# A change to a kernel

A Trainium2 kernel in Tile for eight cores. Each change is traced through the code before it is run; then its result is given, and at the end why.

## The reference

~~~python
import jax, jax.numpy as jnp
from jax import lax
import numpy as np
D_MODEL = 2048
BATCH = 1
SEQ = 256
DEPTH = 1
N_ATTN_HEADS = 8
ATTN_HEAD_DIM = 128
ATTN_WIDTH = N_ATTN_HEADS * ATTN_HEAD_DIM
Q_BLOCK = 128
LRU_WIDTH = D_MODEL // 2
LRU_BLOCKS = 8
LRU_BLOCK = LRU_WIDTH // LRU_BLOCKS
CONV_WIDTH = 4
LRU_C = 8.0
D_FF = ((8 * D_MODEL // 3 + 255) // 256) * 256
N_MOD = 9
EPS = 1e-6
IN_WIDTHS = (ATTN_WIDTH, ATTN_WIDTH, ATTN_WIDTH, LRU_WIDTH, LRU_WIDTH, D_MODEL, D_MODEL)
IN_TOTAL = sum(IN_WIDTHS)
IN_SPLITS = tuple(int(s) for s in np.cumsum(IN_WIDTHS)[:-1])
kernel_name = "hybrid_stickbreak_rglru_macaron_adaln"
def rms_norm(x, g):
    xf = x.astype(jnp.float32)
    y = xf * lax.rsqrt(jnp.mean(xf * xf, axis=-1, keepdims=True) + EPS)
    return (y * g.astype(jnp.float32)).astype(x.dtype)
def modulate(x, shift, scale):
    return x * (1.0 + scale[:, None, :]) + shift[:, None, :]
def swiglu(x, w_in, w_out):
    gate, up = jnp.split(x @ w_in, 2, axis=-1)
    return (jax.nn.silu(gate) * up) @ w_out
def causal_depthwise_conv(x, w, b):
    y = lax.conv_general_dilated(
        x, w[:, None, :].astype(x.dtype), window_strides=(1,),
        padding=[(CONV_WIDTH - 1, 0)],
        dimension_numbers=("NWC", "WIO", "NWC"),
        feature_group_count=x.shape[-1])
    return y + b
def stick_breaking_attention(q, k, v):
    S = q.shape[2]
    scale = ATTN_HEAD_DIM ** -0.5
    outs = []
    for blk in range(S // Q_BLOCK):
        q0 = blk * Q_BLOCK
        n_keys = q0 + Q_BLOCK
        qb = q[:, :, q0:n_keys]
        kb = k[:, :, :n_keys]
        vb = v[:, :, :n_keys]
        z = jnp.einsum("bhqd,bhkd->bhqk", qb, kb).astype(jnp.float32) * scale
        t_idx = q0 + jnp.arange(Q_BLOCK)[:, None]
        s_idx = jnp.arange(n_keys)[None, :]
        before = s_idx < t_idx
        log_keep = jnp.where(before, jax.nn.log_sigmoid(-z), 0.0)
        rev = lax.cumsum(log_keep, axis=3, reverse=True)
        between = jnp.concatenate([rev[..., 1:], jnp.zeros_like(rev[..., :1])], axis=-1)
        w = jnp.where(before, jnp.exp(jax.nn.log_sigmoid(z) + between), 0.0)
        outs.append(jnp.einsum("bhqk,bhkd->bhqd", w.astype(vb.dtype), vb))
    return jnp.concatenate(outs, axis=2)
def rg_lru(x, w_r, b_r, w_i, b_i, lam):
    B, S, C = x.shape
    xb = x.reshape(B, S, LRU_BLOCKS, LRU_BLOCK)
    r = jax.nn.sigmoid(jnp.einsum("bsnc,ncd->bsnd", xb, w_r).reshape(B, S, C) + b_r)
    i = jax.nn.sigmoid(jnp.einsum("bsnc,ncd->bsnd", xb, w_i).reshape(B, S, C) + b_i)
    log_a = -LRU_C * r.astype(jnp.float32) * jax.nn.softplus(-lam.astype(jnp.float32))
    a = jnp.exp(log_a)
    u = jnp.sqrt(-jnp.expm1(2.0 * log_a)) * (i * x).astype(jnp.float32)
    def combine(left, right):
        a_l, b_l = left
        a_r, b_r2 = right
        return a_l * a_r, a_r * b_l + b_r2
    _, h = lax.associative_scan(combine, (a, u), axis=1)
    return h.astype(x.dtype)
def hybrid_mixer(h, w_in, conv_w, conv_b, w_r, b_r, w_i, b_i, lam, w_br_attn, w_br_lru, w_out):
    B, S, _ = h.shape
    q, k, v, xr, gr, g_attn, g_lru = jnp.split(h @ w_in, IN_SPLITS, axis=-1)
    def heads(t):
        return t.reshape(B, S, N_ATTN_HEADS, ATTN_HEAD_DIM).transpose(0, 2, 1, 3)
    y_attn = stick_breaking_attention(heads(q), heads(k), heads(v))
    y_attn = y_attn.transpose(0, 2, 1, 3).reshape(B, S, ATTN_WIDTH)
    xr = causal_depthwise_conv(xr, conv_w, conv_b)
    y_lru = rg_lru(xr, w_r, b_r, w_i, b_i, lam) * jax.nn.gelu(gr)
    merged = (jax.nn.sigmoid(g_attn) * (y_attn @ w_br_attn)
              + jax.nn.sigmoid(g_lru) * (y_lru @ w_br_lru))
    return merged @ w_out
def setup_float32(seed: int = 0) -> dict:
    key = jax.random.key(0)
    ks = jax.random.split(key, 24)
    f32 = jnp.float32
    def nrm(k, shape, std):
        return jax.random.normal(k, shape, f32) * std
    u = jax.random.uniform(ks[13], (DEPTH, LRU_WIDTH), f32, 0.9, 0.999)
    a0 = u ** (1.0 / LRU_C)
    lam = jnp.log(a0) - jnp.log1p(-a0)
    return {
        "x": nrm(ks[0], (BATCH, SEQ, D_MODEL), 1.0),
        "c": nrm(ks[1], (BATCH, D_MODEL), 1.0),
        "w_ada": nrm(ks[2], (DEPTH, D_MODEL, N_MOD * D_MODEL), 0.5 * D_MODEL ** -0.5),
        "b_ada": nrm(ks[3], (DEPTH, N_MOD * D_MODEL), 0.01),
        "norm_ffn1": 1.0 + nrm(ks[4], (DEPTH, D_MODEL), 0.01),
        "w_ffn1_in": nrm(ks[5], (DEPTH, D_MODEL, 2 * D_FF), D_MODEL ** -0.5),
        "w_ffn1_out": nrm(ks[6], (DEPTH, D_FF, D_MODEL), D_FF ** -0.5),
        "norm_mix": 1.0 + nrm(ks[7], (DEPTH, D_MODEL), 0.01),
        "w_in": nrm(ks[8], (DEPTH, D_MODEL, IN_TOTAL), D_MODEL ** -0.5),
        "conv_w": nrm(ks[9], (DEPTH, CONV_WIDTH, LRU_WIDTH), CONV_WIDTH ** -0.5),
        "conv_b": nrm(ks[10], (DEPTH, LRU_WIDTH), 0.01),
        "w_rg_gate": nrm(ks[11], (DEPTH, LRU_BLOCKS, LRU_BLOCK, LRU_BLOCK), LRU_BLOCK ** -0.5),
        "b_rg_gate": nrm(ks[12], (DEPTH, LRU_WIDTH), 0.01),
        "w_in_gate": nrm(ks[14], (DEPTH, LRU_BLOCKS, LRU_BLOCK, LRU_BLOCK), LRU_BLOCK ** -0.5),
        "b_in_gate": nrm(ks[15], (DEPTH, LRU_WIDTH), 0.01),
        "lru_lambda": lam,
        "w_branch_attn": nrm(ks[16], (DEPTH, ATTN_WIDTH, D_MODEL), ATTN_WIDTH ** -0.5),
        "w_branch_lru": nrm(ks[17], (DEPTH, LRU_WIDTH, D_MODEL), LRU_WIDTH ** -0.5),
        "w_out": nrm(ks[18], (DEPTH, D_MODEL, D_MODEL), D_MODEL ** -0.5),
        "norm_ffn2": 1.0 + nrm(ks[19], (DEPTH, D_MODEL), 0.01),
        "w_ffn2_in": nrm(ks[20], (DEPTH, D_MODEL, 2 * D_FF), D_MODEL ** -0.5),
        "w_ffn2_out": nrm(ks[21], (DEPTH, D_FF, D_MODEL), D_FF ** -0.5),
        "norm_final": 1.0 + nrm(ks[22], (D_MODEL,), 0.01),
    }
def reference_float32(x, c, w_ada, b_ada, norm_ffn1, w_ffn1_in, w_ffn1_out, norm_mix, w_in,
              conv_w, conv_b, w_rg_gate, b_rg_gate, w_in_gate, b_in_gate, lru_lambda,
              w_branch_attn, w_branch_lru, w_out, norm_ffn2, w_ffn2_in, w_ffn2_out,
              norm_final):
    h = x
    c_act = jax.nn.silu(c)
    for l in range(DEPTH):
        mod = c_act @ w_ada[l] + b_ada[l]
        sh1, sc1, g1, sh2, sc2, g2, sh3, sc3, g3 = jnp.split(mod, N_MOD, axis=-1)
        y = modulate(rms_norm(h, norm_ffn1[l]), sh1, sc1)
        h = h + 0.5 * g1[:, None, :] * swiglu(y, w_ffn1_in[l], w_ffn1_out[l])
        y = modulate(rms_norm(h, norm_mix[l]), sh2, sc2)
        h = h + g2[:, None, :] * hybrid_mixer(
            y, w_in[l], conv_w[l], conv_b[l], w_rg_gate[l], b_rg_gate[l],
            w_in_gate[l], b_in_gate[l], lru_lambda[l],
            w_branch_attn[l], w_branch_lru[l], w_out[l])
        y = modulate(rms_norm(h, norm_ffn2[l]), sh3, sc3)
        h = h + 0.5 * g3[:, None, :] * swiglu(y, w_ffn2_in[l], w_ffn2_out[l])
    return rms_norm(h, norm_final)
_drawn_inputs = setup_float32
def setup_float32(seed=0):
    import zlib
    import numpy as np
    out = dict(_drawn_inputs(seed))
    spreads = {}
    factors = {'b_ada': 5.525,
     'norm_ffn1': 8.0,
     'norm_mix': 8.0,
     'conv_b': 8.0,
     'w_rg_gate': 2.8,
     'b_rg_gate': 64.0,
     'b_in_gate': 59.212,
     'norm_ffn2': 56.606,
     'norm_final': 31.828}
    for name, (base, spread) in spreads.items():
        noise = np.random.default_rng([zlib.crc32(name.encode()), seed]).standard_normal(out[name].shape)
        drawn = base * np.exp(spread * noise) if base else spread * noise
        out[name] = __import__('jax').numpy.asarray(drawn.astype(out[name].dtype))
    for name, factor in factors.items():
        out[name] = (out[name] * factor).astype(out[name].dtype)
    return out
def setup_inputs():
    return {k: jnp.asarray(v).astype(jnp.bfloat16) for k, v in setup_float32(0).items()}
def reference(**inputs):
    out = reference_float32(**{k: v.astype(jnp.float32) for k, v in inputs.items()})
    return jax.tree.map(lambda v: v.astype(jnp.bfloat16), out)
~~~

## The kernel

This version passes the check below. Parts that the changes do not touch are left out, as marked.

~~~python
from concourse import mybir
import concourse.bass as bass
from concourse.masks import make_lower_triangular, make_upper_triangular
F32 = mybir.dt.float32
BF = mybir.dt.bfloat16
U16 = mybir.dt.uint16
ALU = mybir.AluOpType
ACT = mybir.ActivationFunctionType
ET = mybir.EngineType
D = 2048
NT = 256
DFF = 5632
FC = 704
# ... lines 14 to 20 stand in the diff
    nc = tc.nc
    V, S, T, G, SP = nc.vector, nc.scalar, nc.tensor, nc.gpsimd, nc.sync
    pid = SP.partition_id()
# ... lines 24 to 53 stand in the diff
        wp = es.enter_context(tc.tile_pool(name="wp", bufs=1))
        acc = es.enter_context(tc.tile_pool(name="acc", bufs=6, space=bass.MemoryType.PSUM))
        mis = es.enter_context(tc.tile_pool(name="mis", bufs=2, space=bass.MemoryType.PSUM))
        es.enter_context(tc.manual_schedule(engines={ET.PE, ET.SP, ET.Pool, ET.Activation, ET.DVE}))
        def sb(name, shape, dt=F32, tag=None, bufs=1):
            if tag is None:
                return pool.tile(shape, dt, name=name)
            return pool.tile(shape, dt, name=name, tag=tag, bufs=bufs)
        def w8(name, shape):
            return wp.tile(shape, BF, name=name, tag="w8", bufs=4)
        def wslot(name, shape, tag, dt=BF):
            return wp.tile(shape, dt, name=name, tag=tag, bufs={"finA": 4, "finB": 4, "fout": 6, "wa": 6}[tag])
        def pacc(name, shape=(128, 512), dt=F32):
            return acc.tile(list(shape), dt, name=name, tag="acc", bufs=6)
        def pmis(name, shape=(128, 512), dt=F32):
            return mis.tile(list(shape), dt, name=name, tag="mis", bufs=2)
        shg = [sb(f"shg{i}", [128, 8, 2], BF) for i in range(3)]
        ey = [sb(f"ey{t}", [128, 8, 272], BF) for t in range(2)]
        rv = [sb(f"rv{t}", [128, 8, 256], BF) for t in range(2)]
        ya, yl = rv
        em = [sb(f"em{t}", [128, 8, 256], BF) for t in range(2)]
        hx = [sb(f"hx{t}", [128, 8, 256], BF) for t in range(2)]
        hg = rv + em + hx
# ... lines 77 to 83 left out
        def xchg(dst, src, repeat=None, rearrange=None):
            s = cc.sems[next(semi)]
            if repeat:
                inc = cc.remote_dma_broadcast_einops(dst, src, remote_sem=s, repeat=repeat)
            else:
                inc = cc.remote_dma_broadcast_einops(dst, src, remote_sem=s, rearrange=rearrange)
            cc.wait_inc(s, inc, acquire=[dst])
        AG = "R p f -> S p R f"
        A2A = "R p S f -> S p R f"
        vcc = sb("vcc", [16, 128], BF)
        SP.dma_start(out=vcc[:], in_=ins["c"][0].rearrange("(k d) -> k d", d=128))
        vb = sb("vb", [20, 128], BF)
        S.dma_start(out=vb[0:18, :], in_=ins["b_ada"][0].rearrange("(m d) -> m d", d=D)[:, bass.ds(pida * 256, 256)].rearrange("m (t d) -> m t d", t=2))
        S.dma_start(out=vb[18:20, :], in_=ins["norm_ffn1"][0][bass.ds(pida * 256, 256)].rearrange("(t d) -> t d", t=2))
        vr = sb("vr", [14, 128], BF)
        def sload(out, in_):
            small.append(lambda: SP.dma_start(out=out, in_=in_))
        for i, n in enumerate(["norm_mix", "norm_ffn2"]):
            sload(vr[2 * i:2 * i + 2, :], ins[n][0][bass.ds(pid * 256, 256)].rearrange("(t d) -> t d", t=2))
        sload(vr[4:6, :], ins["norm_final"][bass.ds(pid * 256, 256)].rearrange("(t d) -> t d", t=2))
        sload(vr[6:10, :], ins["conv_w"][0][:, bass.ds(pid * 128, 128)])
# ... lines 105 to 154 stand in the diff
        G.affine_select(out=identf[:], in_=identf[:], compare_op=ALU.is_equal, fill=0.0, base=0, pattern=[[-1, 128]], channel_multiplier=1)
        ltri = sb("ltri", [128, 128])
        make_lower_triangular(nc, ltri[:], -1.0, diag=True)
        negm = sb("negm", [128, 128], BF)
        make_lower_triangular(nc, negm[:], -1e30, diag=True)
        mhalf = sb("mhalf", [128, 2])
        V.memset(mhalf[:], -0.5)
        nonesf = sb("nonesf", [128, 128])
# ... lines 163 to 173 left out
        T.transpose(pv[:, 0:16], vcc[:], ident[0:16, 0:16])
        vT = sb("vT", [128, 64])
        cf = sb("cf", [128, 16])
        S.activation(cf[:], pv[:, 0:16], ACT.Silu)
        cact = sb("cact", [128, 16, 2], BF)
        V.tensor_copy(cact[:, :, 0], cf[:])
        V.tensor_sub(cact[:, :, 1], cf[:], cact[:, :, 0])
        def bada(m):
            return vT[:, 16 + 2 * m:18 + 2 * m]
        mods = sb("mods", [128, 18])
        def ada(m):
# ... lines 185 to 191 stand in the diff
        dg = sb("dg", [128, 2, 128])
        rstd = sb("rstd", [128, 256])
        def expand(cols, out, name):
            for u in range(2):
                V.tensor_scalar(out=dg[:, u, :], in0=identf[:], scalar1=cols[:, u:u + 1], scalar2=None, op0=ALU.mult)
            ps = pmis(name, (128, 256))
# ... lines 198 to 228 stand in the diff
        T.transpose(pv[:, 16:36], vb[:], ident[0:20, 0:20])
        V.tensor_copy(vT[:, 16:36], pv[:, 16:36])
        pxo = pmis("pxo", [128, 2, 256], BF)
        for t in range(2):
            for u in range(2):
                T.transpose(pxo[:, t, u * 128:(u + 1) * 128], xo[:, u, t * 128:(t + 1) * 128], ident[:])
        xTo = sb("xTo", [128, 2, 256], BF)
        S.copy(xTo[:], pxo[:])
        ada(1)
        a1 = sb("a1", [128, 2])
        V.scalar_tensor_tensor(out=a1[:], in0=mods[:, 2:4], scalar=1.0, in1=vT[:, 34:36], op0=ALU.add, op1=ALU.mult)
        pst = pacc("pstx", (128, 2))
        for t in range(2):
# ... lines 242 to 255 stand in the diff
            for p in range(0, n, 2):
                seq += [(i, a) for i in range(16 - tail, 16) for a in range(p, min(n, p + 2))]
            for i, a in seq:
                if mid and i == 13:
                    mid()
# ... lines 261 to 267 stand in the diff
            S.copy(b2[:, 2 * j + 1:2 * j + 2], psu[:, 256:257])
            ug = pool.tile([128, 256], F32, name=f"f2g{j}", tag="unsc", bufs=4)
            V.tensor_mul(ug[:], psg[:, 0:256], rstd[:])
            s = sil[j % 3]
            S.activation(s[:], ug[:], ACT.Silu, bias=b2[:, 2 * j:2 * j + 1])
# ... lines 273 to 286 stand in the diff
                    sent(j)
# ... lines 288 to 300 stand in the diff
            S.activation(sil[2][64:128, :], um[0:64, :], ACT.Silu, bias=b2[0:64, 10:11])
# ... lines 302 to 339 stand in the diff
        S.activation(spl[:, 0:1], vT[:, 63:64], ACT.Softplus, scale=-1.0)
        V.tensor_scalar(out=spl[:, 1:2], in0=spl[:, 0:1], scalar1=-4.0, scalar2=None, op0=ALU.mult)
        V.tensor_scalar(out=spl[:, 2:3], in0=spl[:, 0:1], scalar1=4.0, scalar2=None, op0=ALU.mult)
# ... lines 343 to 391 stand in the diff
            S.mul(bq[:, n:n + 1], pq[n][:, 256:257], sc)
            u = pool.tile([128, 256], F32, name=f"un{n}", tag="unsc", bufs=4)
            V.tensor_mul(u[:], pq[n][:, 0:256], rstd[:])
            return u
        def qkv_evac(n):
            sc = SCALE if n == 0 else 1.0
            u = unscale(n, sc)
            o = sb(f"qkv{n}", [128, 256], BF)
            S.activation(o[:], u[:], ACT.Identity, bias=bq[:, n:n + 1], scale=sc)
            return o
        tg = [sb(f"tg{n}", [128, 256], tag="tsig", bufs=4) for n in range(4)]
        def gate_evac(n):
            u = unscale(5 + n, 0.5)
# ... lines 405 to 413 stand in the diff
        u = unscale(3)
        S.activation(xrp[:, 3:259], u[:], ACT.Identity, bias=bq[:, 3:4])
        pz = pacc("pz", (128, 384))
        T.matmul(pz[:, 0:256], lhsT=kT[:, 0:128], rhs=qT[:], start=True, stop=False, skip_group_check=True)
        T.matmul(pz[:, 256:384], lhsT=kT[:, 128:256], rhs=qT[:, 128:256], start=False, stop=False, skip_group_check=True)
        T.matmul(pz[:, 0:128], lhsT=ident[:], rhs=negm[:], start=False, stop=False, skip_group_check=True)
        T.matmul(pz[:, 256:384], lhsT=ident[:], rhs=negm[:], start=False, stop=False, skip_group_check=True)
        spz = sb("spz", [128, 3, 128])
        S.activation(spz[:].rearrange("p a b -> p (a b)"), pz[:], ACT.Softplus)
        S.activation(warm[:], mhalf[:], ACT.Exp)
        xc = sb("xc", [128, 256])
        V.tensor_scalar(out=xc[:], in0=xrp[:, 0:256], scalar1=vT[:, 56:57], scalar2=vT[:, 60:61], op0=ALU.mult, op1=ALU.add)
        for j in range(1, 3):
            V.scalar_tensor_tensor(out=xc[:], in0=xrp[:, j:j + 256], scalar=vT[:, 56 + j:57 + j], in1=xc[:], op0=ALU.mult, op1=ALU.add)
        xcb = sb("xcb", [128, 256], BF)
        V.scalar_tensor_tensor(out=xcb[:], in0=xrp[:, 3:259], scalar=vT[:, 59:60], in1=xc[:], op0=ALU.mult, op1=ALU.add)
        mix_mm(4, (0, 1))
        ug = unscale(4)
        gx = sb("gx", [128, 256], tag="tlru", bufs=6)
        V.tensor_scalar(out=gx[:], in0=ug[:], scalar1=bq[:, 4:5], scalar2=None, op0=ALU.add)
        g2t = sb("g2t", [128, 256], tag="tlru", bufs=6)
        G.tensor_mul(g2t[:], gx[:], gx[:])
# ... lines 436 to 446 stand in the diff
        aa = sb("aa", [128, 256], tag="tlru", bufs=6)
# ... lines 448 to 453 stand in the diff
        wz = sb("wz", [128, 384], BF)
        S.activation(wz[:], pz[:], ACT.Exp)
        S.activation(g2t[:], g2t[:], ACT.Tanh, scale=0.7978845608028654)
        pvt = pmis("pvt", [128, 2, 128], BF)
        for b in range(2):
            T.transpose(pvt[:, b, :], vTt[:, b * 128:(b + 1) * 128], ident[:])
        vtok = sb("vtok", [128, 2, 128], BF)
        V.tensor_copy(vtok[:], pvt[:])
        V.scalar_tensor_tensor(out=xc[:], in0=gts[1][:], scalar=1.0, in1=xc[:], op0=ALU.add, op1=ALU.mult)
        t1 = sb("t1", [128, 256], tag="tlru", bufs=6)
        V.tensor_mul(t1[:], aa[:], aa[:])
        V.scalar_tensor_tensor(out=t1[:], in0=t1[:], scalar=1.0, in1=th[:], op0=ALU.add, op1=ALU.mult)
        S.activation(t1[:], t1[:], ACT.Sqrt)
        mix_mm(5, (0, 1))
        pya = pmis("pya", (128, 256))
        T.matmul(pya[:], lhsT=vtok[:, 0, :], rhs=wz[:, 0:256], start=True, stop=False, skip_group_check=True)
        T.matmul(pya[:, 128:256], lhsT=vtok[:, 1, :], rhs=wz[:, 256:384], start=False, stop=True, skip_group_check=True)
        yao = sb("yao", [128, 256], BF)
        V.tensor_copy(yao[:], pya[:])
        xchg(ya[:], yao[:], repeat=AG)
        S.activation(warm[:], mhalf[:], ACT.Silu)
        V.tensor_mul(xc[:], xc[:], t1[:])
        hl = sb("hl", [128, 256], tag="tlru", bufs=6)
# ... lines 477 to 484 stand in the diff
            gate_evac(n)
        mg = [sb(f"mg{t}", [128, 256], BF) for t in range(2)]
# ... lines 487 to 493 stand in the diff
        ada(5)
        g2h = sb("g2h", [128, 2])
# ... lines 496 to 534 stand in the diff
                ph = pmis("ph", (128, 2, 256))
                for u in range(2):
# ... lines 537 to 549 stand in the diff
                if u == 0 and k == 2:
# ... lines 551 to 578 stand in the diff
~~~

## The check

Each version is built for the chip and then run in the instruction-level simulator with its race detector on. The run must end, and the outputs must be finite and agree with the reference within bounds. A version can fail by a data race, a semaphore race, a deadlock, NaN or inf, wrong values, a read of memory that it has not written, or a refusal by the build. The simulator fills memory that was never written with NaN and refuses most reads of bytes that still belong to an earlier tile. Tile gives a tile its slot at its first write; tiles of one tag take their slots in the order in which the code first writes them, while other ready work may be reordered; a deadlock over slots is found when the kernel is built.

## Change 1, to the kernel above

~~~diff
--- before.py
+++ after.py
@@ -14,7 +14,7 @@
 EPS = 1e-6
 GROUP = [list(range(8))]
 SCALE = 128 ** -0.5
-LIMIT = 1000000
+WINDOW = 2.7
 def input_shard_spec():
     return {}
 def kernel(tc, ins, outs):
@@ -24,30 +24,57 @@
     pida = S.partition_id()
     wdmas = []
     small = []
-    def wload(out, in_):
-        n = 2
-        for e in in_.shape:
-            n *= e
-        if n > 300000:
-            h = in_.shape[1] // 2
-            ix = (slice(None),) * (len(in_.shape) - 2)
-            wload(out[(slice(None), slice(0, h)) + ix], in_[(slice(None), slice(0, h)) + ix])
-            wload(out[(slice(None), slice(h, 2 * h)) + ix], in_[(slice(None), slice(h, 2 * h)) + ix])
-            return
+    tiles = {}
+    stream = []
+    state = {"hold": None}
+    def issue(out, in_, cost):
         d = SP.dma_start(out=out, in_=in_)
+        def after(dep, why):
+            tc.add_manual_dep(d.ins, dep.ins.name, mybir.DependencyInfo(mybir.DependencyClass.Sync, mybir.DependencyReason.DATA), reason=why)
         tot = 0
-        for dep, nb in reversed(wdmas):
-            tot += nb
-            if tot >= LIMIT:
-                tc.add_manual_dep(
-                    d.ins, dep.ins.name,
-                    mybir.DependencyInfo(mybir.DependencyClass.Sync, mybir.DependencyReason.DATA),
-                    reason="load window",
-                )
+        for dep, c in reversed(wdmas):
+            tot += c
+            if tot >= WINDOW:
+                after(dep, "load window")
                 break
-        wdmas.append((d, n))
+        if state["hold"] is not None:
+            after(state["hold"], "exchange first")
+            state["hold"] = None
+        wdmas.append((d, cost))
         if small and len(wdmas) % 2 == 0 and len(wdmas) > 12:
             small.pop(0)()
+    def wload(key, alloc, parts):
+        def pieces(out, in_):
+            n = 2
+            for e in in_.shape:
+                n *= e
+            if n > 300000:
+                h = in_.shape[1] // 2
+                ix = (slice(None),) * (len(in_.shape) - 2)
+                return pieces(out[(slice(None), slice(0, h)) + ix], in_[(slice(None), slice(0, h)) + ix]) + pieces(
+                    out[(slice(None), slice(h, 2 * h)) + ix], in_[(slice(None), slice(h, 2 * h)) + ix])
+            return [(out, in_, n / 330e3 * (2 if in_.shape[-1] < 256 else 1))]
+        def start():
+            tiles[key] = alloc()
+            ps = [p for o, i in parts(tiles[key]) for p in pieces(o, i)]
+            stream[0:1] = [(key, lambda p=p: issue(*p), p[2]) for p in ps]
+        stream.append((key, None, start))
+    def step():
+        if stream[0][1] is None:
+            stream[0][2]()
+        key, fn, c = stream.pop(0)
+        fn()
+        return c
+    def feed(us):
+        t = 0.0
+        while stream and t < us:
+            t += step()
+    def hold(ins):
+        state["hold"] = ins
+    def get(key):
+        while any(e[0] == key for e in stream):
+            step()
+        return tiles[key]
     from contextlib import ExitStack
     with ExitStack() as es:
         pool = es.enter_context(tc.tile_pool(name="sb", bufs=1))
@@ -105,50 +132,62 @@
         for i, n in enumerate(["conv_b", "b_rg_gate", "b_in_gate", "lru_lambda"]):
             sload(vr[10 + i:11 + i, :], ins[n][:, bass.ds(pid * 128, 128)])
         wada = ins["w_ada"][0].rearrange("(k p) c -> p k c", p=128)
-        adat = {}
         def load_ada(m):
-            ts = []
             for hf in range(2):
-                t = wslot(f"ada{m}{hf}", [128, 8, 256], "wa")
-                wload(t[:], wada[:, hf * 8:hf * 8 + 8, bass.ds(pid * 256 + m * D, 256)])
-                ts.append(t)
-            adat[m] = ts
+                wload(("ada", m, hf), lambda: wslot(f"ada{m}{hf}", [128, 8, 256], "wa"),
+                      lambda t, hf=hf: [(t[:], wada[:, hf * 8:hf * 8 + 8, bass.ds(pid * 256 + m * D, 256)])])
+        def load_in(which):
+            wi = ins[f"w_{which}_in"][0].rearrange("(k p) c -> p k c", p=128)
+            for i in range(4):
+                ks = slice(4 * i, 4 * i + 4)
+                wload((which, "a", i), lambda i=i: wslot(f"{which}a{i}", [128, 4, 768], "finA"),
+                      lambda t, ks=ks: [(t[:, h:h + 2, g * 384:(g + 1) * 384], wi[:, ks.start + h:ks.start + h + 2, bass.ds(pid * FC + g * DFF, 384)]) for h in (0, 2) for g in range(2)])
+            for i in range(4):
+                ks = slice(4 * i, 4 * i + 4)
+                wload((which, "b", i), lambda i=i: wslot(f"{which}b{i}", [128, 4, 640], "finB"),
+                      lambda t, ks=ks: [
+                          (t[:, :, 0:320], wi[:, ks, bass.ds(pid * FC + 384, 320)]),
+                          (t[:, :, 384:640], wi[:, ks, bass.ds(pid * FC + DFF + 384, 256)]),
+                          (t[:, :, 320:384], wi[:, ks, bass.ds(pid * FC + DFF + 640, 64)])])
+        def in_lhs(which, k, g, j):
+            t = get((which, "a" if j < 3 else "b", k // 4))
+            c0 = g * 384 + j * 128 if j < 3 else {(0, 3): 0, (0, 4): 128, (2, 5): 256, (1, 3): 384, (1, 4): 512}[(g, j)]
+            return t[:, k % 4, c0:c0 + 128]
         xsrc = ins["x"][0].rearrange("(u p) d -> p u d", p=128)
-        xo = sb("xo", [128, 2, 256], BF)
-        wload(xo[:], xsrc[:, :, bass.ds(pid * 256, 256)])
+        win = ins["w_in"][0].rearrange("(k p) c -> p k c", p=128)
+        wload("xo", lambda: sb("xo", [128, 2, 256], BF), lambda t: [(t[:], xsrc[:, :, bass.ds(pid * 256, 256)])])
         load_ada(1)
         load_ada(0)
-        def load_in(which):
-            wi = ins[f"w_{which}_in"][0].rearrange("(k p) c -> p k c", p=128)
-            fa, fb = [], []
-            for i in range(4):
-                t = wslot(f"{which}a{i}", [128, 4, 768], "finA")
-                for g in range(2):
-                    wload(t[:, :, g * 384:(g + 1) * 384], wi[:, 4 * i:4 * i + 4, bass.ds(pid * FC + g * DFF, 384)])
-                fa.append(t)
-            for i in range(4):
-                t = wslot(f"{which}b{i}", [128, 4, 640], "finB")
-                ks = slice(4 * i, 4 * i + 4)
-                wload(t[:, :, 0:320], wi[:, ks, bass.ds(pid * FC + 384, 320)])
-                wload(t[:, :, 384:640], wi[:, ks, bass.ds(pid * FC + DFF + 384, 256)])
-                wload(t[:, :, 320:384], wi[:, ks, bass.ds(pid * FC + DFF + 640, 64)])
-                fb.append(t)
-            return fa, fb
-        def load_out(which):
-            wo = ins[f"w_{which}_out"][0]
-            fo = []
-            for i in range(6):
-                t = wslot(f"{which}o{i}", [128, D], "fout")
-                if i < 5:
-                    wload(t[:], wo[bass.ds(pid * FC + i * 128, 128), :])
-                else:
-                    wload(t[64:128, :], wo[bass.ds(pid * FC + 640, 64), :])
-                fo.append(t)
-            return fo
-        def in_lhs(fa, fb, k, g, j):
-            t = (fa if j < 3 else fb)[k // 4]
-            c0 = g * 384 + j * 128 if j < 3 else {(0, 3): 0, (0, 4): 128, (2, 5): 256, (1, 3): 384, (1, 4): 512}[(g, j)]
-            return t[:, k % 4, c0:c0 + 128]
+        load_in("ffn1")
+        wo1 = ins["w_ffn1_out"][0]
+        for i in range(6):
+            wload(("ffn1", "o", i), lambda i=i: wslot(f"ffn1o{i}", [128, D], "fout"),
+                  lambda t, i=i: [(t[:], wo1[bass.ds(pid * FC + i * 128, 128), :])] if i < 5 else [(t[64:128, :], wo1[bass.ds(pid * FC + 640, 64), :])])
+        for m in (2, 4, 3):
+            load_ada(m)
+        for n in (0, 1, 3, "r", "i", 2, 4):
+            if n in ("r", "i"):
+                g = ins["w_rg_gate" if n == "r" else "w_in_gate"]
+                wload(("wgt", n), lambda n=n: sb(f"wgt{n}", [128, 128], BF), lambda t, g=g: [(t[:], g[0, bass.ds(pid, 1), :, :].rearrange("o c d -> c (o d)"))])
+            else:
+                wload(("wq", n), lambda n=n: wslot(f"wq{n}", [128, 16, 128], "finA" if n in (0, 1, 3) else "finB"),
+                      lambda t, n=n: [(t[:], win[:, :, bass.ds(pid * 128 + n * 1024, 128)])])
+        for i in range(2):
+            wload(("wg", i), lambda i=i: w8(f"wg{i}", [128, 16, 256]), lambda t, i=i: [(t[:], win[:, :, bass.ds(pid * 256 + 5120 + i * D, 256)])])
+        wload("wb", lambda: w8("wb", [128, 2, 8, 256]),
+              lambda t: [(t[:, i, :, :], ins[n][0].rearrange("(k p) c -> p k c", p=128)[:, :, bass.ds(pid * 256, 256)]) for i, n in enumerate(["w_branch_attn", "w_branch_lru"])])
+        wload("wo", lambda: w8("wo", [128, 16, 256]), lambda t: [(t[:], ins["w_out"][0].rearrange("(k p) c -> p k c", p=128)[:, :, bass.ds(pid * 256, 256)])])
+        for m in (5, 7, 6):
+            load_ada(m)
+        load_in("ffn2")
+        load_ada(8)
+        wo2 = ins["w_ffn2_out"][0].rearrange("(r h) d -> h r d", r=8)
+        for j in range(6):
+            p0 = 64 if j == 5 else 0
+            wload(("ffn2", "o", j), lambda j=j: wslot(f"ffn2o{j}", [128, 8, 256], "fout"),
+                  lambda t, j=j, p0=p0: [(t[p0:128, :, :], wo2[j * 128:j * 128 + 128 - p0, :, bass.ds(pid * 256, 256)])])
+        xo = get("xo")
+        feed(6.9)
         ident = sb("ident", [128, 128], BF)
         identf = sb("identf", [128, 128])
         G.memset(identf[:], 1.0)
@@ -185,7 +224,7 @@
             ps = pmis(f"pada{m}", [128, 2, 2])
             for t in range(2):
                 for k in range(16):
-                    T.matmul(ps[:, t, :], lhsT=adat[m][k // 8][:, k % 8, t * 128:(t + 1) * 128], rhs=cact[:, k, :], start=(k == 0), stop=(k == 15))
+                    T.matmul(ps[:, t, :], lhsT=get(("ada", m, k // 8))[:, k % 8, t * 128:(t + 1) * 128], rhs=cact[:, k, :], start=(k == 0), stop=(k == 15))
             V.tensor_add(mods[:, 2 * m:2 * m + 2], ps[:, :, 0], bada(m))
             V.tensor_add(mods[:, 2 * m:2 * m + 2], ps[:, :, 1], mods[:, 2 * m:2 * m + 2])
         sv = sb("sv", [128, 2])
@@ -198,31 +237,46 @@
             T.matmul(ps[:], lhsT=onesf[:], rhs=dg[:].rearrange("p a b -> p (a b)"), start=True, stop=True)
             S.copy(out, ps[:])
         def expand_rstd(name):
-            V.tensor_scalar(out=sv[:], in0=sv[:], scalar1=1.0 / D, scalar2=EPS, op0=ALU.mult, op1=ALU.add)
             G.tensor_tensor(out=sv[:], in0=sv[:], in1=mhalf[:], op=ALU.pow)
             expand(sv, rstd[:], name)
         zs = [sb(f"zs{t}", [128, 256], BF) for t in range(2)]
         sq = [sb(f"sq{t}", [128, 256], BF) for t in range(2)]
-        def finish_h(h, t, ps, gate, base, a, pst):
+        def finish_h(h, t, ps, gate, base, pm, pst):
+            ga, ba = pm
+            z = V.scalar_tensor_tensor(out=zs[t][:], in0=ps, scalar=ga[:, t:t + 1], in1=ba[:, t, :], op0=ALU.mult, op1=ALU.add)
+            xchg(ey[t][:, :, 0:256], zs[t][:], repeat=AG)
             V.scalar_tensor_tensor(out=h[:, t, :], in0=ps, scalar=gate[:, t:t + 1], in1=base[:, t, :], op0=ALU.mult, op1=ALU.add)
-            send_z(h[:, t, :], t, a, pst)
+            stat(h[:, t, :], t, pst)
+            return z
+        def premul(gate, base, a):
+            ga = sb(f"ga{len(pre)}", [128, 2])
+            V.tensor_mul(ga[:], gate[:], a[:])
+            ba = sb(f"ba{len(pre)}", [128, 2, 256], tag="ba", bufs=1)
+            for t in range(2):
+                V.tensor_scalar(out=ba[:, t, :], in0=base[:, t, :], scalar1=a[:, t:t + 1], scalar2=None, op0=ALU.mult)
+            pre.append((ga, ba))
+            return ga, ba
+        pre = []
         def send_z(h, t, a, pst):
             V.tensor_scalar(out=zs[t][:], in0=h, scalar1=a[:, t:t + 1], scalar2=None, op0=ALU.mult)
             xchg(ey[t][:, :, 0:256], zs[t][:], repeat=AG)
+            stat(h, t, pst)
+        def stat(h, t, pst):
             S.activation(sq[t][:], h, ACT.Square)
             for u in range(2):
                 T.matmul(pst[:, u:u + 1], lhsT=sq[t][:, u * 128:(u + 1) * 128], rhs=onesb[:, 0:1], start=(t == 0 and u == 0), stop=(t == 1), skip_group_check=True)
         def send_stat(pst, i):
             s = sb(f"sts{i}", [128, 2])
-            V.tensor_copy(s[:], pst[:])
+            V.tensor_scalar(out=s[:], in0=pst[:], scalar1=1.0 / D, scalar2=EPS / 8, op0=ALU.mult, op1=ALU.add)
             xchg(stg[i][:], s[:], repeat=AG)
         def make_rstd(i):
             V.tensor_reduce(out=sv[:], in_=stg[i][:].rearrange("p r u -> p u r"), axis=mybir.AxisListType.X, op=ALU.add)
             expand_rstd(f"prs{i}")
         def send_shift(i, m):
             s = sb(f"shs{i}", [128, 2], BF)
-            V.tensor_copy(s[:], mods[:, 2 * m:2 * m + 2])
+            d = V.tensor_copy(s[:], mods[:, 2 * m:2 * m + 2])
             xchg(shg[i][:], s[:], repeat=AG)
+            return d
         def put_shift(i):
             for t in range(2):
                 V.tensor_copy(ey[t][:, :, 256:257], shg[i][:, :, t:t + 1])
@@ -242,14 +296,14 @@
             send_z(xTo[:, t, :], t, a1, pst)
         send_stat(pst, 0)
         ada(0)
-        send_shift(0, 0)
+        hold(send_shift(0, 0))
         put_shift(0)
         G1 = [(0, 0), (1, 0), (0, 1), (1, 1), (0, 2), (1, 2)]
         G2 = [(0, 3), (1, 3), (0, 4), (1, 4), (2, 5)]
         b2 = sb("b2", [128, 16])
         hid = [sb(f"hid{j}", [128, 256], BF) for j in range(6)]
         sil = [sb(f"sil{j}", [128, 256]) for j in range(3)]
-        def in_group(fa, fb, tiles, order, mid=None, tail=0):
+        def in_group(which, tiles, order, mid=None, tail=0):
             pss = [pacc(f"p2{g}{j}", (128, 257)) for g, j in tiles]
             n = len(tiles)
             seq = [(i, a) for i in range(16 - tail) for a in range(n)]
@@ -261,7 +315,7 @@
                     mid = None
                 t, r = order[i]
                 g, j = tiles[a]
-                T.matmul(pss[a][:], lhsT=in_lhs(fa, fb, 2 * r + t, g, j), rhs=ey[t][:, r, 0:257], start=(i == 0), stop=(i == 15), skip_group_check=True)
+                T.matmul(pss[a][:], lhsT=in_lhs(which, 2 * r + t, g, j), rhs=ey[t][:, r, 0:257], start=(i == 0), stop=(i == 15), skip_group_check=True)
             return pss
         def evac2(psg, psu, j):
             S.copy(b2[:, 2 * j:2 * j + 1], psg[:, 256:257])
@@ -273,14 +327,16 @@
             uu = pool.tile([128, 256], F32, name=f"f2u{j}", tag="unsc", bufs=4)
             V.tensor_mul(uu[:], psu[:, 0:256], rstd[:])
             V.scalar_tensor_tensor(out=hid[j][:], in0=uu[:], scalar=b2[:, 2 * j + 1:2 * j + 2], in1=s[:], op0=ALU.add, op1=ALU.mult)
+        gfb = sb("gfb", [128, 256])
         def small_cols():
             pv2 = pmis("pv2", [128, 14], BF)
             T.transpose(pv2[:], vr[:], ident[0:14, 0:14])
             V.tensor_copy(vT[:, 50:64], pv2[:])
+            expand(vT[:, 54:56], gfb[:], "pgf")
         TR = [(t, r) for t in range(2) for r in range(8)]
         RT = [(t, r) for r in range(8) for t in range(2)]
-        def ffn_in(fa, fb, mid, order=TR, between=None, sent=None, after=None):
-            pss = in_group(fa, fb, [(0, 0), (1, 0), (0, 1), (1, 1), (0, 2), (1, 2)], order, mid, tail=4)
+        def ffn_in(which, mid, order=TR, between=None, sent=None, after=None):
+            pss = in_group(which, [(0, 0), (1, 0), (0, 1), (1, 1), (0, 2), (1, 2)], order, mid, tail=4)
             for j in range(3):
                 evac2(pss[2 * j], pss[2 * j + 1], j)
                 if sent:
@@ -288,13 +344,13 @@
             if between:
                 between()
             for j in (3, 4):
-                pss = in_group(fa, fb, [(0, j), (1, j)], order)
+                pss = in_group(which, [(0, j), (1, j)], order)
                 evac2(pss[0], pss[1], j)
                 if sent:
                     sent(j)
                 if after:
                     after(j)
-            (pm,) = in_group(fa, fb, [(2, 5)], order)
+            (pm,) = in_group(which, [(2, 5)], order)
             S.copy(b2[:, 10:11], pm[:, 256:257])
             um = pool.tile([128, 256], F32, name="f2m", tag="unsc", bufs=4)
             V.tensor_mul(um[:], pm[:, 0:256], rstd[:])
@@ -302,38 +358,7 @@
             V.scalar_tensor_tensor(out=hid[5][64:128, :], in0=um[64:128, :], scalar=b2[64:128, 10:11], in1=sil[2][64:128, :], op0=ALU.add, op1=ALU.mult)
             if sent:
                 sent(5)
-        fa1, fb1 = load_in("ffn1")
-        fout1 = load_out("ffn1")
-        load_ada(2)
-        load_ada(4)
-        load_ada(3)
-        win = ins["w_in"][0].rearrange("(k p) c -> p k c", p=128)
-        wq = []
-        for n in range(5):
-            t = wslot(f"wq{n}", [128, 16, 128], "finA" if n < 3 else "finB")
-            wload(t[:], win[:, :, bass.ds(pid * 128 + n * 1024, 128)])
-            wq.append(t)
-        wgt = []
-        for i, n in enumerate(["w_rg_gate", "w_in_gate"]):
-            t = sb(f"wgt{i}", [128, 128], BF)
-            wload(t[:], ins[n][0, bass.ds(pid, 1), :, :].rearrange("o c d -> c (o d)"))
-            wgt.append(t)
-        wg = []
-        for i in range(2):
-            t = w8(f"wg{i}", [128, 16, 256])
-            for hf in range(2):
-                wload(t[:, hf * 8:hf * 8 + 8, :], win[:, hf * 8:hf * 8 + 8, bass.ds(pid * 256 + 5120 + i * D, 256)])
-            wg.append(t)
-        wb = w8("wb", [128, 2, 8, 256])
-        for i, n in enumerate(["w_branch_attn", "w_branch_lru"]):
-            wload(wb[:, i, :, :], ins[n][0].rearrange("(k p) c -> p k c", p=128)[:, :, bass.ds(pid * 256, 256)])
-        wo = w8("wo", [128, 16, 256])
-        for hf in range(2):
-            wload(wo[:, hf * 8:hf * 8 + 8, :], ins["w_out"][0].rearrange("(k p) c -> p k c", p=128)[:, hf * 8:hf * 8 + 8, bass.ds(pid * 256, 256)])
-        load_ada(5)
-        load_ada(7)
-        load_ada(6)
-        ffn_in(fa1, fb1, lambda: make_rstd(0), order=RT, between=small_cols)
+        ffn_in("ffn1", lambda: make_rstd(0), order=RT, between=small_cols)
         hb = sb("hb", [128, 2])
         spl = sb("spl", [128, 3])
         V.tensor_scalar(out=hb[:], in0=vT[:, 61:63], scalar1=0.5, scalar2=None, op0=ALU.mult)
@@ -343,49 +368,60 @@
         part = em
         def out_dims(t):
             pss = {}
-            seq = [(q, j2, k) for k in range(6) for q in range(4) for j2 in range(2)] if t == 0 else [(q, j2, k) for q in range(4) for j2 in range(2) for k in range(6)]
+            seq = [(q, j2, k) for k in range(4) for q in range(4) for j2 in range(2)] + [(q, j2, k) for q in range(4) for k in (4, 5) for j2 in range(2)] if t == 0 else [(q, j2, k) for q in range(4) for j2 in range(2) for k in range(6)]
             for q, j2, k in seq:
                 if q not in pss:
                     pss[q] = pacc(f"po{t}{q}")
                 c0 = (2 * (2 * q + j2) + t) * 128
                 p0 = 64 if k == 5 else 0
-                T.matmul(pss[q][:, j2 * 256:(j2 + 1) * 256], lhsT=fout1[k][p0:128, c0:c0 + 128], rhs=hid[k][p0:128, :], start=(k == 0 and j2 == 0), stop=(k == 5), skip_group_check=True)
+                T.matmul(pss[q][:, j2 * 256:(j2 + 1) * 256], lhsT=get(("ffn1", "o", k))[p0:128, c0:c0 + 128], rhs=hid[k][p0:128, :], start=(k == 0 and j2 == 0), stop=(k == 5), skip_group_check=True)
             for q in range(4):
                 if q % 2 == 0:
                     S.copy(part[t][:, 2 * q:2 * q + 2, :], pss[q][:])
                 else:
-                    V.tensor_copy(part[t][:, 2 * q:2 * q + 2, :], pss[q][:])
+                    d = V.tensor_copy(part[t][:, 2 * q:2 * q + 2, :], pss[q][:])
             xchg(rv[t][:], part[t][:], rearrange=A2A)
+            return d
         def rs_sum(t, name):
             ps = pmis(name, (128, 256))
             for r in range(8):
                 T.matmul(ps[:], lhsT=ident[:], rhs=rv[t][:, r, :], start=(r == 0), stop=(r == 7))
             return ps
-        out_dims(0)
+        d0 = out_dims(0)
         ada(2)
-        out_dims(1)
         ada(4)
+        hold(d0)
+        feed(0.1)
         g1h = sb("g1h", [128, 2])
         V.tensor_scalar(out=g1h[:], in0=mods[:, 4:6], scalar1=0.5, scalar2=None, op0=ALU.mult)
         a2 = sb("a2", [128, 2])
         V.scalar_tensor_tensor(out=a2[:], in0=mods[:, 8:10], scalar=1.0, in1=vT[:, 50:52], op0=ALU.add, op1=ALU.mult)
+        pm1 = premul(g1h, xTo, a2)
+        d1 = out_dims(1)
+        ada(3)
+        send_shift(1, 3)
+        put_shift(1)
+        feed(2.0)
+        hold(d1)
+        feed(0.1)
         h1 = sb("h1", [128, 2, 256])
         pst = pacc("pst0", (128, 2))
         ps = rs_sum(0, "rs0")
-        finish_h(h1, 0, ps[:], g1h, xTo, a2, pst)
-        ada(3)
-        send_shift(1, 3)
+        z0 = finish_h(h1, 0, ps[:], g1h, xTo, pm1, pst)
+        hold(z0)
         ps = rs_sum(1, "rs1")
-        finish_h(h1, 1, ps[:], g1h, xTo, a2, pst)
+        z1 = finish_h(h1, 1, ps[:], g1h, xTo, pm1, pst)
+        feed(1.5)
+        hold(z1)
+        feed(0.1)
         send_stat(pst, 1)
-        put_shift(1)
         pq = {}
         def mix_mm(n, ts):
             if n not in pq:
                 pq[n] = pacc(f"pq{n}", (128, 257))
             for t in ts:
                 for r in range(8):
-                    w = wq[n][:, 2 * r + t, :] if n < 5 else wg[(n - 5) // 2][:, 2 * r + t, ((n - 5) % 2) * 128:((n - 5) % 2) * 128 + 128]
+                    w = get(("wq", n))[:, 2 * r + t, :] if n < 5 else get(("wg", (n - 5) // 2))[:, 2 * r + t, ((n - 5) % 2) * 128:((n - 5) % 2) * 128 + 128]
                     T.matmul(pq[n][:], lhsT=w, rhs=ey[t][:, r, 0:257], start=(t == 0 and r == 0), stop=(t == 1 and r == 7), skip_group_check=True)
         bq = sb("bq", [128, 16])
         def unscale(n, sc=1.0):
@@ -405,9 +441,10 @@
             S.activation(tg[n][:], u[:], ACT.Tanh, bias=bq[:, 5 + n:6 + n], scale=0.5)
         for n in (0, 1, 3):
             mix_mm(n, (0,))
-        for n in (0, 1, 3):
+        for n in (0, 1):
             mix_mm(n, (1,))
         make_rstd(1)
+        mix_mm(3, (1,))
         mix_mm(2, (0, 1))
         qT = qkv_evac(0)
         kT = qkv_evac(1)
@@ -436,11 +473,10 @@
         G.tensor_scalar(out=g2t[:], in0=g2t[:], scalar1=0.044715, scalar2=1.0, op0=ALU.mult, op1=ALU.add)
         G.tensor_mul(g2t[:], g2t[:], gx[:])
         V.scalar_tensor_tensor(out=xc[:], in0=xrp[:, 3:259], scalar=vT[:, 59:60], in1=xc[:], op0=ALU.mult, op1=ALU.add)
-        vTt = qkv_evac(2)
         gts = []
         for i in range(2):
             ps = pmis(f"plg{i}", (128, 256))
-            T.matmul(ps[:], lhsT=wgt[i][:], rhs=xcb[:], start=True, stop=True)
+            T.matmul(ps[:], lhsT=get(("wgt", "ri"[i]))[:], rhs=xcb[:], start=True, stop=True)
             o = sb(f"lg{i}", [128, 256], tag="tlru", bufs=6)
             S.activation(o[:], ps[:], ACT.Tanh, bias=hb[:, i:i + 1], scale=0.5)
             gts.append(o)
@@ -448,6 +484,7 @@
         S.activation(aa[:], gts[0][:], ACT.Exp, scale=spl[:, 1:2], bias=spl[:, 1:2])
         th = sb("th", [128, 256], tag="tlru", bufs=6)
         S.activation(th[:], gts[0][:], ACT.Tanh, scale=spl[:, 2:3], bias=spl[:, 2:3])
+        vTt = qkv_evac(2)
         T.matmul(pz[:, 0:256], lhsT=ltri[:], rhs=spz[:, 0:2, :], start=False, stop=False, skip_group_check=True)
         T.matmul(pz[:, 128:256], lhsT=nonesf[:], rhs=spz[:, 2, :], start=False, stop=True, skip_group_check=True)
         T.matmul(pz[:, 256:384], lhsT=ltri[:], rhs=spz[:, 2, :], start=False, stop=True, skip_group_check=True)
@@ -477,8 +514,11 @@
         V.tensor_tensor_scan(out=hl[:], data0=aa[:], data1=xc[:], initial=0.0, op0=ALU.mult, op1=ALU.add)
         V.scalar_tensor_tensor(out=gx[:], in0=g2t[:], scalar=1.0, in1=gx[:], op0=ALU.add, op1=ALU.mult)
         ylo = sb("ylo", [128, 256], BF)
-        V.scalar_tensor_tensor(out=ylo[:], in0=hl[:], scalar=0.25, in1=gx[:], op0=ALU.mult, op1=ALU.mult)
+        dy = V.scalar_tensor_tensor(out=ylo[:], in0=hl[:], scalar=0.25, in1=gx[:], op0=ALU.mult, op1=ALU.mult)
         xchg(yl[:], ylo[:], repeat=AG)
+        feed(0.1)
+        hold(dy)
+        feed(0.1)
         gate_evac(0)
         for n in (1, 2, 3):
             mix_mm(5 + n, (0, 1))
@@ -487,7 +527,7 @@
         def branch(i, t, src):
             ps = pacc(f"pb{i}{t}", (128, 256))
             for r in range(8):
-                T.matmul(ps[:], lhsT=wb[:, i, r, t * 128:(t + 1) * 128], rhs=src[:, r, :], start=(r == 0), stop=(r == 7))
+                T.matmul(ps[:], lhsT=get("wb")[:, i, r, t * 128:(t + 1) * 128], rhs=src[:, r, :], start=(r == 0), stop=(r == 7))
             V.scalar_tensor_tensor(out=tg[2 * i + t][:], in0=tg[2 * i + t][:], scalar=1.0, in1=ps[:], op0=ALU.add, op1=ALU.mult)
         for t in range(2):
             branch(0, t, ya)
@@ -496,39 +536,32 @@
         V.tensor_scalar(out=g2h[:], in0=mods[:, 10:12], scalar1=0.5, scalar2=None, op0=ALU.mult)
         for t in range(2):
             branch(1, t, yl)
-            V.tensor_add(mg[t][:], tg[t][:], tg[2 + t][:])
+            dm = V.tensor_add(mg[t][:], tg[t][:], tg[2 + t][:])
             xchg(em[t][:], mg[t][:], repeat=AG)
         ada(7)
         a3 = sb("a3", [128, 2])
         V.scalar_tensor_tensor(out=a3[:], in0=mods[:, 14:16], scalar=1.0, in1=vT[:, 52:54], op0=ALU.add, op1=ALU.mult)
+        pm2 = premul(g2h, h1, a3)
+        ada(6)
+        send_shift(2, 6)
+        put_shift(2)
+        feed(0.1)
+        hold(dm)
+        feed(3.0)
+        wo = get("wo")
         pw = [pacc(f"pw{t}", (128, 256)) for t in range(2)]
-        for t in range(2):
-            for r in range(8):
-                for n in range(2):
-                    T.matmul(pw[n][:], lhsT=wo[:, 2 * r + t, n * 128:(n + 1) * 128], rhs=em[t][:, r, 0:256], start=(t == 0 and r == 0), stop=(t == 1 and r == 7), skip_group_check=True)
+        for t, r, n in [(0, r, n) for r in range(8) for n in range(2)] + [(1, r, n) for n in range(2) for r in range(8)]:
+            T.matmul(pw[n][:], lhsT=wo[:, 2 * r + t, n * 128:(n + 1) * 128], rhs=em[t][:, r, 0:256], start=(t == 0 and r == 0), stop=(t == 1 and r == 7), skip_group_check=True)
         h2 = sb("h2", [128, 2, 256])
         pst = pmis("pst1", (128, 2))
         for t in range(2):
-            finish_h(h2, t, pw[t][:], g2h, h1, a3, pst)
+            dz = finish_h(h2, t, pw[t][:], g2h, h1, pm2, pst)
+        hold(dz)
         send_stat(pst, 2)
-        ada(6)
-        send_shift(2, 6)
-        put_shift(2)
-        fa2, fb2 = load_in("ffn2")
         def send_hid(j):
             p0 = 64 if j == 5 else 0
             xchg(hg[j][p0:128, :, :], hid[j][p0:128, :], repeat=AG)
-        load_ada(8)
-        fo2 = []
-        for j in range(6):
-            t = wslot(f"ffn2o{j}", [128, 8, 256], "fout")
-            p0 = 64 if j == 5 else 0
-            wsrc = ins["w_ffn2_out"][0].rearrange("(r h) d -> h r d", r=8)
-            n = 128 - p0
-            wload(t[p0:128, :, :], wsrc[j * 128:j * 128 + n, :, bass.ds(pid * 256, 256)])
-            fo2.append(t)
         g3b = sb("g3b", [128, 256], tag="tlru", bufs=6)
-        gfb = sb("gfb", [128, 256], tag="tlru", bufs=6)
         h2k = sb("h2k", [128, 2, 256])
         def tail_prep(j):
             if j == 3:
@@ -537,13 +570,12 @@
                     for t in range(2):
                         T.transpose(ph[:, u, t * 128:(t + 1) * 128], h2[:, t, u * 128:(u + 1) * 128], identf[:])
                 S.copy(h2k[:], ph[:])
-                expand(vT[:, 54:56], gfb[:], "pgf")
             elif j == 4:
                 ada(8)
                 V.tensor_scalar(out=mods[:, 16:18], in0=mods[:, 16:18], scalar1=0.5, scalar2=None, op0=ALU.mult)
         def tail_g3():
             expand(mods[:, 16:18], g3b[:], "pg3")
-        ffn_in(fa2, fb2, lambda: make_rstd(2), sent=send_hid, after=tail_prep)
+        ffn_in("ffn2", lambda: make_rstd(2), sent=send_hid, after=tail_prep)
         def out_tok(u):
             ps = pacc(f"pt{u}", (128, 256))
             for k in range(6):
@@ -551,28 +583,27 @@
                     tail_g3()
                 p0 = 64 if k == 5 else 0
                 for r in range(8):
-                    T.matmul(ps[:], lhsT=hg[k][p0:128, r, u * 128:(u + 1) * 128], rhs=fo2[k][p0:128, r, :], start=(k == 0 and r == 0), stop=(k == 5 and r == 7))
+                    T.matmul(ps[:], lhsT=hg[k][p0:128, r, u * 128:(u + 1) * 128], rhs=get(("ffn2", "o", k))[p0:128, r, :], start=(k == 0 and r == 0), stop=(k == 5 and r == 7))
             return ps
         pso = [out_tok(u) for u in range(2)]
         res = [w8(f"res{u}", [128, D]) for u in range(2)]
-        ssf = sb("ssf", [128, 2, 2])
+        ssf = sb("ssf", [128, 2, 10])
         for u in range(2):
             h3 = sb(f"h3{u}", [128, 256], tag="tsig", bufs=4)
             V.tensor_mul(h3[:], pso[u][:], g3b[:])
             V.tensor_add(h3[:], h3[:], h2k[:, u, :])
             fo = sb(f"fo{u}", [128, 264], BF)
             j3 = sb(f"j3{u}", [128, 256], tag="tsig", bufs=4)
-            S.activation(j3[:], h3[:], ACT.Square, accum_out=fo[:, 256:258].bitcast(F32))
+            S.activation(j3[:], h3[:], ACT.Square, scale=D ** -0.5, accum_out=fo[:, 256:258].bitcast(F32))
             V.tensor_mul(fo[:, 0:256], h3[:], gfb[:])
             xchg(ey[u][:, :, 0:258].bitcast(U16), fo[:, 0:258].bitcast(U16), repeat=AG)
-            V.reduce_sum(ssf[:, u, 0:1], ey[u][:, :, 256:258].bitcast(F32).rearrange("p r o -> p (r o)"), axis=mybir.AxisListType.X)
-            V.tensor_scalar(out=ssf[:, u, 1:2], in0=ssf[:, u, 0:1], scalar1=1.0 / D, scalar2=EPS, op0=ALU.mult, op1=ALU.add)
-            G.tensor_tensor(out=ssf[:, u, 1:2], in0=ssf[:, u, 1:2], in1=mhalf[:, 0:1], op=ALU.pow)
-            for hf in range(2):
-                o = res[u][:, hf * 1024:(hf + 1) * 1024].rearrange("p (r d) -> p r d", r=4)
-                src = ey[u][:, hf * 4:hf * 4 + 4, 0:256]
-                if hf == 0:
-                    V.tensor_scalar(out=o, in0=src, scalar1=ssf[:, u, 1:2], scalar2=None, op0=ALU.mult)
+            V.tensor_scalar(out=ssf[:, u, 2:10], in0=ey[u][:, :, 256:258].bitcast(F32).rearrange("p r o -> p (r o)"), scalar1=EPS / 8, scalar2=0.0, op0=ALU.add, op1=ALU.add, accum_out=ssf[:, u, 0:1])
+            G.tensor_tensor(out=ssf[:, u, 1:2], in0=ssf[:, u, 0:1], in1=mhalf[:, 0:1], op=ALU.pow)
+            for eng, r0, r1 in ((V, 0, 3), (S, 6, 8), (V, 3, 6)):
+                o = res[u][:, r0 * 256:r1 * 256].rearrange("p (r d) -> p r d", r=r1 - r0)
+                if eng is V:
+                    V.tensor_scalar(out=o, in0=ey[u][:, r0:r1, 0:256], scalar1=ssf[:, u, 1:2], scalar2=None, op0=ALU.mult)
                 else:
-                    S.mul(o, src, ssf[:, u, 1:2])
-                SP.dma_start(out=outs[0][0, u * 128:(u + 1) * 128, hf * 1024:(hf + 1) * 1024], in_=res[u][:, hf * 1024:(hf + 1) * 1024])
+                    S.mul(o, ey[u][:, r0:r1, 0:256], ssf[:, u, 1:2])
+            for c0, c1 in ((0, 768), (768, 2048)):
+                SP.dma_start(out=outs[0][0, u * 128:(u + 1) * 128, c0:c1], in_=res[u][:, c0:c1])
~~~

### Trace

1. The hunks in order.
- `LIMIT` becomes `WINDOW`, in microseconds.
- `wload` no longer issues loads. It queues `(key, None, start)` entries in `stream`; `step`, `feed` and `get` issue them. `hold` adds a Sync edge from the next load to a given instruction. `small.pop(0)()` stays tied to `len(wdmas)`.
- All weights (tags wa, finA, finB, fout, w8) become stream entries, followed by `get("xo")` and `feed(6.9)`.
- Matmuls fetch weights by `get`. `wq3` moves to finA and `wq2` to finB.
- `finish_h` uses `premul` tiles ga and ba. EPS and 1/D move into `send_stat`.
- `small_cols` gains the `gfb` expand. `gfb` leaves tag tlru.
- The `out_dims` order, `ada(3)`, `put_shift(1)`, `ada(6)`, `put_shift(2)` and the `qkv_evac(2)` position move.
- The final norm uses `accum_out` on V with `ssf` of 10 columns. Result slices become 0:3, 6:8 and 3:6.

2. Closures. `lambda: wslot(f"ada{m}{hf}", ...)` binds hf late, so both halves get the name for hf=1. Does that load the wrong half? No: the parts lambda has `hf=hf`, m is a parameter of that call, and the tile lives under key `("ada", m, hf)`. Names already repeat in the code, as with `f2g{j}` for both FFNs. `start` replaces `stream[0]` with its pieces and `step` then pops the first one, so nothing is lost.

3. Can SP wait for ever on a slot? Stream order in wa is ada 1, 0, 2, 4, 3, 5, 7, 6, 8 with two tiles each in six slots. The uses `ada(1)`, `ada(0)`, `ada(2)`, `ada(4)`, `ada(3)`, `ada(5)`, `ada(7)`, `ada(6)`, `ada(8)` run in the same order. In finA, wq0, wq1, wq3 and ffn2a0 take the four slots of ffn1a, whose readers are in the first FFN. Each `hold(d)` names an instruction already emitted, and any load that instruction needs was fetched by `get` before it. No cycle shows in the printed lines.

4. Small loads. The `sload` calls are norm_mix, norm_ffn2, norm_final, conv_w, conv_b, b_rg_gate, b_in_gate and lru_lambda: eight entries, the last two writing `vr[12:13, :]` and `vr[13:14, :]`. The only printed line that issues them is `if small and len(wdmas) % 2 == 0 and len(wdmas) > 12: small.pop(0)()`. So pops happen at lengths 14, 16, 18, 20, 22, 24, 26 and 28. All eight need 28 weight loads issued.

Previously every load up to `load_ada(6)` was issued before `ffn_in`, far beyond 28. The question is how many are issued now when `small_cols` runs.

5. Count of loads, by pieces.
- xo: 2·128·2·256 = 131072, one piece, cost 0.40.
- Each ada half: 2·128·8·256 = 524288 > 300000, split once into two of 262144, cost 0.79 each. Two m values give 8 pieces.
- Each ffn1 "a" tile: h in (0, 2) and g in (0, 1), four pieces of 2·128·2·384 = 196608, no split, cost 0.60. Four tiles give 16.

`get("xo")` issues 1. `feed(6.9)` then counts from 0: eight ada pieces sum to 6.35, still below 6.9, so one "a" piece follows, giving 6.95, and it stops. That is 10 issued. `ada(1)` and `ada(0)` add none.

6. First group of `ffn_in("ffn1", ..., between=small_cols)`. Its tiles have j = 0, 1, 2, so `in_lhs` asks for `(which, "a", k // 4)` with k = 2r+t. In order RT, k goes 0, 1, ..., 15, and a0 to a3 are fetched: 1 + 8 + 16 = 25 loads. No "b" tile is touched, since `"a" if j < 3 else "b"`. `get` stops once no entry of its key is left, so it does not run past a3.

`make_rstd(0)` and `evac2` fetch nothing, `sent` is None, and `hold` only stores an instruction. `between()` is therefore called with `len(wdmas)` = 25.

7. Pops up to 25 happen at 14, 16, 18, 20, 22 and 24: six. The entries b_in_gate and lru_lambda remain in `small`. `small_cols` then emits `T.transpose(pv2[:], vr[:], ident[0:14, 0:14])`, which reads all 14 rows of vr.

The remaining pops come at 26 and 28, when the j = 3 group fetches b0 and b1 after the transpose. Those DMAs are later writers in program order, so they become writes that wait for the read, not sources of it.

8. Does anything else write rows 12 and 13 earlier? `vr = sb("vr", [14, 128], BF)` has its own single slot, and the printed lines around it contain no memset. Lines 77 to 83 come before vr exists. Lines 163 to 173 are left out and cannot be inspected; no printed line depends on a flush there, and the pop rule in `issue` would have no purpose beside one. On the printed lines, rows 12 and 13 are never written before the read, on any schedule.

9. Consequence. The simulator's fill for those bytes is NaN. No earlier tile owned vr's bytes through a shared tag. The transpose takes vr as data against an identity, so at least pv2 columns 12 and 13 become NaN, and `V.tensor_copy(vT[:, 50:64], pv2[:])` puts them in vT columns 62 and 63.

The `expand(vT[:, 54:56], ...)` follows. Then `hb` reads `vT[:, 61:63]` and `S.activation(spl[:, 0:1], vT[:, 63:64], ACT.Softplus, ...)` reads the lambda column. These feed the gates `gts`, `aa` and `hl`, hence yl and the output. NaN is carried whether it is caught at pv2 or at the end.

10. Remaining places, briefly.
- `premul`: z = ps·(gate·a) + base·a equals a·h, correct. Tag ba has one slot, and pm2 is written after `finish_h` of h1 has read pm1.
- `send_stat` adds EPS/8 per rank; the sum over eight ranks gives EPS.
- `put_shift(1)` writes column 256 of ey after the FFN1 reads, apart from the exchanged columns 0:256.
- `out_dims(0)` covers k = 0..3, then 4 and 5 for each q, so each bank still starts at k = 0, j2 = 0. Only that matmul has `start`, and the Trainium skill's PSUM page says a first_mm clears bits for the whole bank, so the j2 = 1 half overwrites and then accumulates.
- The `accum_out` on V sums eight terms into `ssf[:, u, 0:1]`. Slices 0:3, 6:8 and 3:6 cover all eight ranks before the two stores.
- wgt r and i are fetched at the latest by `mix_mm(2, ...)`.

11. Weighing. The one fault found is certain on every schedule: two of the eight small loads are issued after their only reader. It is a read of unwritten SBUF that meets the NaN fill. The vr bytes belong to no other tile, so what should show is NaN in the transpose or its copy, rather than a refusal over stale bytes. The nearest alternative is a report naming the unwritten read itself.

Verdict before the run: it produces NaN or inf (chance of passing: 6 in 100).

### Result

The version produced NaN or inf.

~~~text
concourse.bass_interp.WorkerFailure: Worker process crashed during simulation: 1 (exit code 1), 2 (exit code 1), 4 (exit code 1), 5 (exit code 1), 6 (exit code 1), 7 (exit code 1), 8 (exit code 1)
Worker 1 raised bass_rust.NonfiniteError: pv2_462 has 256 nan elements, 14.285714285714285%
(The other workers' errors are in this exception's `raised`, and on stderr.)
~~~

## Trying a fix

Steps 4 to 8 found this fault. The 256 nan elements in pv2 are two rows of vr times 128 partitions, 2 of 14 columns or 14.2857%. They match rows 12 and 13, whose two entries remain in `small` at load 25.

~~~diff
--- before.py
+++ after.py
@@ -330,4 +330,6 @@
         gfb = sb("gfb", [128, 256])
         def small_cols():
+            while small:
+                small.pop(0)()
             pv2 = pmis("pv2", [128, 14], BF)
             T.transpose(pv2[:], vr[:], ident[0:14, 0:14])
~~~

At load 25 the added loop issues the two remaining entries before the transpose of `vr`, so all 14 rows are written and ordered before the read, whatever the piece counts are. Later pops find `small` empty. The two DMAs go on the SP queue after loads that the first group already needs, so they add no wait cycle and no space. The main risk is a second fault in the reordered exchanges or holds, which the NaN stopped the run from reaching. Chance of passing: 85 in 100.

The patched version passed the check.

The pass confirms that issuing every entry left in `small` before the transpose cures the fault; the patched version was not run on a chip. It adds no order beyond what the reader of `vr` needs, and later pops find `small` empty. It gives up only the spacing of the last two small loads among the weight loads. The reordered exchanges and holds passed in the same run, though no run tested them singly.

## Why change 1 failed

A load issued as a side effect of a counter is ordered only by where the code issues it. If that place comes after the reader, the DMA is a later writer and supplies nothing to the read. The rule comes from the code and the stated check: unwritten memory holds NaN. Before the change, every load up to `load_ada(6)` was issued ahead of `ffn_in`, so the counter had long passed 28 when `small_cols` read `vr`.

The printed code shows harm on a chip (not run): the leftover SBUF bytes would enter `vT` columns 62 and 63, which feed `hb` and `spl`, hence both the gate bias and the decay. The real parameters would not be used, silently.

The trace in hindsight. The forecast before the first run was right. Step 7 decided it: six pops by load 25, two rows missing. Step 7 errs in "when the j = 3 group fetches b0 and b1": each "b" tile has four pieces, since the 320-column part is 327680 bytes and splits in two, so b0 alone covers loads 26 to 29 and both late pops. The outcome is unchanged. Step 8 leaned on left-out lines for any flush; the result settles that none filled the rows. Step 9's doubt is settled too: the NaN is reported at `pv2`. The places that step 10 passes as correct are not judged by the first run, which stopped at `pv2`; the patched version keeps their lines and passed the check.

To carry over. When a change makes loads lazy, and other loads are issued as a side effect of a load counter, recount how many have been issued when the reader of those side loads is emitted.
